# A change to a kernel

A Trainium2 kernel in Tile for eight cores. Each change is traced through the code before it is run; then its result is given, and at the end why.

## The inputs

From the reference program:

~~~python
D_MODEL = 1024
BATCH = 1
SEQ = 512
DEPTH = 1
HEAD_DIM = 64
NORM_EPS = 1e-6
RWKV_HEADS = 8
RWKV_WIDTH = RWKV_HEADS * HEAD_DIM
LORA_DECAY = 64
LORA_AAA = 64
LORA_GATE = 128
RWKV_COLS = 3 * RWKV_WIDTH + LORA_DECAY + LORA_AAA + LORA_GATE
RWKV_SPLITS = (RWKV_WIDTH, 2 * RWKV_WIDTH, 3 * RWKV_WIDTH,
               3 * RWKV_WIDTH + LORA_DECAY, 3 * RWKV_WIDTH + LORA_DECAY + LORA_AAA)
RWKV_GN_EPS = 64e-5
CONV_WIDTH = 512
CONV_K = 3
CONV_COLS = 3 * CONV_WIDTH
ATTN_GROUPS = ((128, 1), (512, 4), (2048, 16))
HEADS_PER_GROUP = 4
ATTN_HEADS = HEADS_PER_GROUP * len(ATTN_GROUPS)
ATTN_WIDTH = ATTN_HEADS * HEAD_DIM
ATTN_COLS = 3 * ATTN_WIDTH
ATTN_OUT_WIDTH = HEADS_PER_GROUP * HEAD_DIM
ALIBI_MAX_EXP = 8.0
N_BRANCH = 3
GATE_COLS = N_BRANCH * D_MODEL
IN_COLS = RWKV_COLS + CONV_COLS + ATTN_COLS + GATE_COLS
IN_SPLITS = (RWKV_COLS, RWKV_COLS + CONV_COLS, RWKV_COLS + CONV_COLS + ATTN_COLS)
D_FF = ((8 * D_MODEL + 767) // 768) * 256
~~~

The reference program's inputs, by name, type and shape, before any split over the cores:

~~~text
x: bfloat16 [1, 512, 1024]
norm_mix_pre: bfloat16 [1, 1024]
norm_mix_post: bfloat16 [1, 1024]
norm_ffn_pre: bfloat16 [1, 1024]
norm_ffn_post: bfloat16 [1, 1024]
w_in: bfloat16 [1, 1024, 8704]
rwkv_mu: bfloat16 [1, 1792]
rwkv_w0: bfloat16 [1, 512]
rwkv_w_up: bfloat16 [1, 64, 512]
rwkv_a0: bfloat16 [1, 512]
rwkv_a_up: bfloat16 [1, 64, 512]
rwkv_g_up: bfloat16 [1, 128, 512]
rwkv_k_k: bfloat16 [1, 512]
rwkv_k_a: bfloat16 [1, 512]
rwkv_r_k: bfloat16 [1, 8, 64]
rwkv_ln_w: bfloat16 [1, 512]
rwkv_ln_b: bfloat16 [1, 512]
conv_w: bfloat16 [1, 3, 512]
w_branch: bfloat16 [1, 1280, 1024]
w_out: bfloat16 [1, 1024, 1024]
w_ffn_in: bfloat16 [1, 1024, 5632]
w_ffn_out: bfloat16 [1, 2816, 1024]
~~~

## The kernel

This version passes the check below. Parts that the changes do not touch are left out, as marked.

~~~python
import math
import ml_dtypes
import numpy as np
import concourse.bass as bass
from concourse import mybir
from concourse.replica_groups import get_cc_xor_peer_info
BF = mybir.dt.bfloat16
F32 = mybir.dt.float32
ACT = mybir.ActivationFunctionType
OP = mybir.AluOpType
AX = mybir.AxisListType
GROUPS = [list(range(8))]
OFF_CONV, OFF_ATT, OFF_GATE = 1792, 3328, 5632
PAD = 16
def input_shard_spec():
    ax = ("core_a", "core_b", "hbm")
    return {
        "x": (None, ax, None),
        "rwkv_w0": (None, ax),
        "rwkv_a0": (None, ax),
# ... lines 21 to 31 left out
def _tables():
# ... lines 33 to 36 left out
    for lv in range(7):
        b = 1 << lv
        m = (r // (2 * b) == c // (2 * b)) & (r % (2 * b) >= b) & (c % (2 * b) < b)
        mats.append(m.T if lv else m)
# ... lines 41 to 55 left out
    for pid in range(8):
# ... lines 57 to 59 left out
        for g in range(3):
# ... lines 61 to 65 left out
            if g == 0:
                ki, kp = (np.arange(512) // 4) * 4.0, np.arange(512) % 4
                ko = 768
            else:
                ki, kp = qi, qp
# ... lines 71 to 77 left out
            aug[pid, 3:6, ko:ko + n] = kp
# ... lines 79 to 81 left out
def kernel(tc, ins, outs):
    nc = tc.nc
    x, w_in, out = ins["x"], ins["w_in"], outs[0]
# ... lines 85 to 89 left out
    G, SP = nc.gpsimd, nc.sync
    vp = nc.vector.partition_id()
    jv = nc.vector.snap((vp % 2) * 2)
    NOSYNC = mybir.DependencyInfo(mybir.DependencyClass.NoSync, mybir.DependencyReason.DATA)
    class InOrder:
        def __init__(self, eng):
            self.eng, self.last = eng, None
        def __getattr__(self, name):
            f = getattr(self.eng, name)
            def call(*a, **kw):
                i = f(*a, **kw)
                if self.last is not None:
                    tc.add_manual_dep(i.ins, self.last.ins.name, NOSYNC, reason="issue order")
# ... lines 103 to 105 left out
    V, S, T = InOrder(nc.vector), InOrder(nc.scalar), InOrder(nc.tensor)
# ... lines 107 to 112 left out
    ):
        cur = [sb]
        def mk(shape, dt, name, **kw):
            return cur[0].tile(shape, dt, name=name, **kw)
        def mkp(shape, dt, name, **kw):
            return sb.tile(shape, dt, name=name, **kw)
        def bank(tag, shape=(128, 512), dt=F32, name="pt"):
            return ps.tile(list(shape), dt, name=name, tag=tag, bufs={"A": 4, "B": 2, "C": 2}[tag])
        mm, tr = T.matmul, T.transpose
        pending, extra, owed, held = [], [], [0], set()
# ... lines 123 to 128 left out
        def fill(n, ev=1):
            owed[0] = min(owed[0], 0) + n
            fresh = set()
            while owed[0] > 0:
                for lst, k in ((pending, 0), (extra, 0), (extra, 1)):
                    if len(lst) > k and lst[k] not in fresh and (ev > 0 or lst[k] not in held):
                        break
                else:
                    short.append((int(owed[0]), len(pending), len(extra)))
                    return
                g = lst[k]
                if g in held:
                    held.discard(g)
                    ev -= 1
                n = advance(lst, k)
                if n is None:
                    held.add(g)
                    fresh.add(g)
                elif n is True:
                    fresh.add(g)
                else:
                    owed[0] -= n
        short = []
        def require(g):
            while g in extra:
                held.discard(extra[0])
                advance(extra)
        def need(g):
            for lst in (pending, extra):
# ... lines 158 to 169 left out
        SP.dma_start(out=x_own[:], in_=x[0])
# ... lines 171 to 173 left out
        for n, nm in enumerate(["norm_mix_pre", "norm_mix_post", "norm_ffn_pre", "norm_ffn_post"]):
            (SP if n % 2 else nc.scalar).dma_start(out=gn[n * 8:(n + 1) * 8, :], in_=ins[nm][0].rearrange("(k p) -> k p", p=128))
        SP.dma_start(out=w_lora[:], in_=w_in[0, :, 1536:1792].rearrange("(k p) c -> p k c", p=128))
        pid = SP.partition_id()
        hd = SP.snap(pid // 2)
        jj = SP.snap(pid % 2)
        for n in range(3):
            SP.dma_start(out=w_rkv[:, :, n], in_=w_in[0, :, bass.ds(pid * 64 + n * 512, 64)].rearrange("(k p) c -> p k c", p=128))
        mu_b = mk([128, 3, 64], BF, "mu_b")
        SP.dma_start(out=mu_b[:], in_=ins["rwkv_mu"][:, 0:1536].rearrange("o (n c) -> o n c", n=3)[:, :, bass.ds(pid * 64, 64)]
                     .to_broadcast([128, 3, 64]))
        mu_c = mk([128, 2], BF, "mu_c")
        SP.dma_start(out=mu_c[:], in_=ins["rwkv_mu"][0, 1536:1792].rearrange("(n p) -> p n", n=2))
        ident, sut, sui = cbf[:, 0], cbf[:, 1], cbf[:, 2]
        w_za = mk([128, 128], BF, "w_za")
# ... lines 189 to 197 stand in the diff
            nm = ["rwkv_k_k", "rwkv_k_a", "rwkv_r_k", "rwkv_ln_w", "rwkv_ln_b"][n]
            src = ins[nm][0] if nm == "rwkv_r_k" else ins[nm][:]
            return SP.dma_start(out=prm[:, n, :], in_=src.to_broadcast([128, 64]))
        param(0)
        param(1)
        mhalf = mkp([128, 4], F32, "mhalf")
        G.memset(mhalf[:], -0.5)
        ones_bf = mkp([128, 128], BF, "ones_bf")
        G.memset(ones_bf[:], 1.0)
        ones_f = mkp([128, 128], F32, "ones_f")
        G.memset(ones_f[:], 1.0)
        Hs = [mk([128, 4, PAD + 512], BF, f"H{n}") for n in range(2)]
        for n in range(2):
            G.memset(Hs[n][:, :, 0:PAD], 0.0)
# ... lines 212 to 214 left out
        G.memset(Z[:, :, 0:PAD], 0.0)
# ... lines 216 to 220 left out
        V.tensor_copy(out=identf[:], in_=ident[0:64, 0:64])
        tp = bank("A", (128, 8, 64), BF)
        for k in range(8):
            tr(tp[:, k], x_own[:, k * 128:(k + 1) * 128], ident[0:64, 0:64])
        gps = bank("A", (128, 32), BF)
        tr(gps[:], gn[:], ident[0:32, 0:32])
        gcol = mkp([128, 32], F32, "gcol")
        def gb(n):
            return gcol[:, n * 8:(n + 1) * 8].unsqueeze(2).to_broadcast([128, 8, 64])
        ssa = mk([64, 1], F32, "ssa")
        V.tensor_tensor(ssa[:], ss0[:, 0:1], ss0[:, 1:2], OP.add)
        ssb0 = mk([64, 1], F32, "ssb0")
        V.tensor_scalar(ssb0[:], ssa[:], 1.0 / 1024, 1e-6, OP.mult, OP.add)
        rs0 = mk([64, 1], F32, "rs0")
        G.tensor_tensor(rs0[:], ssb0[:], mhalf[0:64, 0:1], OP.pow)
        xT = mkp([128, 8, 64], BF, "xT")
        S.copy(xT[:], tp[:])
        V.tensor_copy(out=gcol[:], in_=gps[:])
        xg0 = mk([128, 8, 64], F32, "xg0")
        V.tensor_tensor(xg0[:], tp[:], gb(0), OP.mult)
        def bcast_rows(rr, name):
            dgr = mk([64, 64], F32, name + "_dg")
            V.tensor_scalar(dgr[:], identf[:], rr, None, OP.mult)
            prb = bank("B", (128, 64))
# ... lines 245 to 248 left out
        V.tensor_tensor(h_own[:], xg0[:], rb0[:].unsqueeze(1).to_broadcast([128, 8, 64]), OP.mult)
# ... lines 250 to 257 left out
        zl = bank("A", (128, 2, 64))
# ... lines 259 to 262 left out
        S.copy(z_own[:], zl[:])
# ... lines 264 to 268 left out
        tc.add_manual_dep(gather_h(1).ins, z_sent.ins.name, NOSYNC, reason="issue order")
        def warm(n):
            pw = bank("A")
            for _ in range(n):
                mm(pw[:, 0:128], lhsT=ones_bf[:], rhs=ones_bf[:], start=True, stop=True, skip_group_check=True)
        warm(14)
        gsq = mkp([128, 8, 3], BF, "gsq")
        V.tensor_copy(out=gsq[:, :, 0], in_=ones_bf[:, 0:8])
        gsf = mkp([128, 8], F32, "gsf")
        V.tensor_tensor(gsf[:], gcol[:, 8:16], gcol[:, 8:16], OP.mult)
        V.tensor_copy(out=gsq[:, :, 1], in_=gsf[:])
# ... lines 280 to 283 left out
        G.tensor_tensor(xsq[:], xT[:], xT[:], OP.mult)
        xg = mkp([128, 8, 64], F32, "xg")
        G.tensor_tensor(xg[:], xT[:], gb(2), OP.mult)
        xg1 = mkp([128, 8, 64], F32, "xg1")
        G.tensor_tensor(xg1[:], xT[:], gb(1), OP.mult)
        sA = mkp([64, 1], F32, "sA")
        halves = mkp([64, NQ], F32, "halves")
        G.memset(halves[:], 0.0)
        for q in range(NQ):
            G.memset(halves[q * TQ:(q + 1) * TQ, q:q + 1], 1.0)
        ident32 = mkp([64, 64], F32, "ident32")
        V.tensor_scalar(ident32[:], identf[:], 32.0, None, OP.mult)
        mu_f = mk([128, 2], F32, "mu_f")
        V.tensor_copy(out=mu_f[:], in_=mu_c[:])
        omu = mk([128, 2], F32, "omu")
        V.tensor_scalar(omu[:], mu_f[:], -1.0, 1.0, OP.mult, OP.add)
        wr_f = w_rkv[:].rearrange("p k n c -> p k (n c)")
        for q in range(2):
# ... lines 302 to 307 stand in the diff
            d = SP.dma_start(out=out_, in_=in_)
            tc.add_manual_dep(d.ins, seen_i.ins.name, SYNC, reason="behind the gather")
        def cols(off, n):
            return w_in[0, :, bass.ds(off, n)].rearrange("(k p) c -> p k c", p=128)
        late(cf[:], d_cf[:, 0:386])
        late(cbf[:, 4:10], d_cbf[:, 4:10])
        w_xk = mk([128, 8, 2, 64], BF, "w_xk")
        late(w_xk[:, :, 0], cols(pid * 64 + (OFF_CONV + 1024), 64))
        late(w_xk[:, :, 1], cols(hd * 64 + (OFF_ATT + 768), 64))
        for n in range(2, 5):
# ... lines 318 to 322 left out
        SP.dma_start(out=g_up[:], in_=ins["rwkv_g_up"][0])
        w_gate = mk([128, 8, 3, 128], BF, "w_gate")
        late(w_gate[:, :, 1, :], cols(pid * 128 + (OFF_GATE + 1024), 128))
        w_att = mk([128, 8, 8, 64], BF, "w_att")
        for s, (sec, g) in enumerate([(0, 0), (0, 1), (0, 2), (1, 1), (1, 2), (2, 0), (2, 1), (2, 2)]):
            late(w_att[:, :, s, :], cols(hd * 64 + (OFF_ATT + sec * 768 + g * 256), 64))
# ... lines 329 to 331 left out
        k12 = mk([76, 2, 256], BF, "kT12")
        k0 = mk([76, 512], BF, "kT0")
        for t_, lo, hi in ((q1_[64:76].rearrange("p a b -> p (a b)"), 0, 768), (k0[64:76], 768, 1280),
                           (k12[64:76].rearrange("p a b -> p (a b)"), 1280, 1792)):
            late(t_, d_aug[bass.ds(pid, 1), :, lo:hi].rearrange("o p f -> (o p) f"))
        cvw_b = mk([64, 3], BF, "cvw_b")
        SP.dma_start(out=cvw_b[:], in_=ins["conv_w"][0].rearrange("n c -> c n"))
# ... lines 339 to 345 left out
        w_br = mkp([128, 10, 1024], BF, "w_br")
        late(w_br[:, 4:10], ins["w_branch"][0, 512:1280].rearrange("(k p) c -> p k c", p=128))
        late(w_br[:, 0:4], ins["w_branch"][0, 0:512].rearrange("(k p) c -> p k c", p=128))
        w_o = mkp([128, 8, 1024], BF, "w_o")
        late(w_o[:], ins["w_out"][0].rearrange("(k p) c -> p k c", p=128))
        def Hc(k, c, sh=0):
            return Hk(k)[:, PAD - sh + c * 128:PAD - sh + (c + 1) * 128]
        def mb(m, n=2):
            return m.unsqueeze(1).to_broadcast([128, n, 128])
        def bc(ap, n=2):
            return ap.unsqueeze(1).to_broadcast([128, n, 64])
        def bc2(ap):
            return ap.unsqueeze(2).to_broadcast([128, 2, 64])
        tts = [[mk([128, 2, 2, 128], BF, f"tt{n}_{c}") for c in range(2)] for n in range(2)]
        lts = [mk([128, 2, 128], BF, f"lt{c}") for c in range(2)]
        lms = [[mk([128, 2, 2, 128], BF, f"lm{n}_{c}") for c in range(2)] for n in range(3)]
        hsel = mk([128, 8, 2, 128], BF, "hsel")
# ... lines 363 to 369 stand in the diff
        yc_r = mk([64, 8, 32], BF, "yc_r")
        gtr = [mkp([128, 8, 64], BF, f"gtr{n}") for n in range(3)]
        def a2a(dst, src, pat, name):
            with tc.collective(replica_groups=GROUPS, shared_outs=[dst[:]], sems=1, stream=name) as cc:
                (rv,) = cc.sems
                inc = cc.remote_dma_broadcast_einops(dst[:], src[:], remote_sem=rv, rearrange=pat)
                cc.wait_inc(rv, inc, acquire=[dst[:]])
        def g_x():
            px = bank("A")
            for k in range(8):
                mm(px[:], lhsT=w_xk[:, k].rearrange("p a b -> p (a b)"), rhs=Hk(k)[:, PAD:], start=k == 0, stop=k == 7)
                yield 512
            yield None
            S.copy(k0[0:64], px[64:128])
            S.copy(xcs[:], px[0:64])
        def g_qk():
            pq = bank("A", (128, 2, 256))
            for n in range(2):
                for k in range(8):
                    mm(pq[:, n], lhsT=w_att[:, k, 2 * n:2 * n + 2].rearrange("p a b -> p (a b)"), rhs=hs_(k),
                       start=(n == 0 and k == 0), stop=(n == 1 and k == 7))
                    yield 256
            yield None
            S.activation(q1_[0:64, 0], pq[0:64, 0], ACT.Copy, scale=0.125)
# ... lines 394 to 405 stand in the diff
                for k in range(8):
                    mm(pv[:, c], lhsT=Hc(k, c), rhs=w_att[:, k, 5], start=(c == 0 and k == 0), stop=False)
                    yield 64
            for pp in range(2):
                for k in range(8):
# ... lines 411 to 417 stand in the diff
            sl = slice(pp * 128, (pp + 1) * 128)
            sA = bank("CA"[pp])
            sB = bank("CB"[pp])
            for g in range(3):
                n = 512 if g == 0 else 128
                o = sA[:] if g == 0 else sB[:, 128 * g - 128:128 * g]
                kt = k0[:] if g == 0 else k12[:, g - 1, sl]
                mo = 0 if g == 0 else 384 + 128 * g
                mm(o, lhsT=ident, rhs=amask[:, pp, mo:mo + n], start=g < 2, stop=False)
# ... lines 427 to 429 left out
            nm = mk([128, 3], F32, f"nm{pp}")
# ... lines 431 to 433 left out
            pe = pes[pp] = mk([128, 768], BF, f"pe{pp}")
            l_ = mk([128, 2], F32, f"l{pp}")
            S.activation(pe[:, 0:512], sA[:], ACT.Exp, bias=nm[:, 2:3], accum_out=l_[:, 0:1])
            S.activation(pe[:, 512:768], sB[:, 0:256], ACT.Exp, bias=nm[:, 2:3], accum_out=l_[:, 1:2])
            rls[pp] = l_
        def g_div(pp, wait):
# ... lines 440 to 442 left out
            rl = mk([128, 2], F32, f"rl{pp}")
            V.tensor_tensor(rl[:, 0:1], rls[pp][:, 0:1], rls[pp][:, 1:2], OP.add)
            V.reciprocal(rl[:, 1:2], rl[:, 0:1])
            dgs[pp] = mk([128, 128], BF, f"dg{pp}")
            V.tensor_scalar(dgs[pp][:], ident, rl[:, 1:2], None, OP.mult)
            yield True
        yc_v = yc_s[:].rearrange("p s (w q) -> p s w q", q=2)
        ptss = [None, None]
        def g_pt(pp):
            pts = ptss[pp] = mk([128, 6, 128], BF, f"pts{pp}")
            for lo, hi in ((0, 4), (4, 6)):
                pt_ps = bank("A", (128, 4, 128))
                for n in range(lo, hi):
                    mm(pt_ps[:, n - lo], lhsT=pes[pp][:, n * 128:(n + 1) * 128], rhs=dgs[pp][:], start=n == lo, stop=n == hi - 1)
                if lo == 0:
                    S.copy(pts[:, lo:hi], pt_ps[:, 0:hi - lo])
                else:
                    V.tensor_copy(out=pts[:, lo:hi], in_=pt_ps[:, 0:hi - lo])
                yield 128 * (hi - lo)
        def g_py(pp, wait):
# ... lines 463 to 473 stand in the diff
        def g_conv():
            cvw = mk([64, 3], F32, "cvw")
            V.tensor_copy(out=cvw[:], in_=cvw_b[:])
            u = mk([64, 514], F32, "u")
            G.memset(u[:, 0:2], 0.0)
            require(gx)
            p1 = bank("A")
            for k in range(8):
                mm(p1[:], lhsT=w_conv[:, k].rearrange("p a b -> p (a b)"), rhs=Hk(k)[:, PAD:], start=k == 0, stop=k == 7)
# ... lines 483 to 485 left out
            S.copy(bsb[:], p1[64:128])
# ... lines 487 to 492 left out
            G.tensor_tensor(v1[:], v1[:], v2[:], OP.add)
# ... lines 494 to 496 left out
            G.tensor_tensor(v1[:], v1[:], v3[:], OP.add)
            G.tensor_tensor(yb_s[:], v1[:].rearrange("p (s t) -> p s t", s=8),
                            bsb[:].rearrange("p (s t) -> p s t", s=8), OP.mult)
            a2a(yb_r, yb_s, "R p S t -> S p R t", "yb")
        def g_gate(n):
            pg = bank("A")
# ... lines 503 to 509 left out
            G.tensor_scalar(gts[:], tgt[:].rearrange("p (s t) -> p s t", s=8), 0.5, 0.5, OP.mult, OP.add)
            a2a(gtr[n], gts, "R p S t -> S p R t", f"gate{n}")
        def g_sq():
            pA = bank("A", (64, 1))
            for k in range(8):
                mm(pA[:], lhsT=xsq[:, k], rhs=ones_bf[:, 0:1], start=k == 0, stop=k == 7)
            yield 256
            yield None
            V.tensor_scalar(sA[:], pA[:], 1024e-6, None, OP.add)
# ... lines 519 to 522 left out
        lmx = [mk([128, 512], F32, f"lmix{n}") for n in range(2)]
        def shift_mix(n, rows_, dst):
            V.scalar_tensor_tensor(dst, Z[rows_, n, PAD - 1:PAD + 511], mu_f[rows_, n:n + 1], lmx[n][rows_], OP.mult, OP.add)
        late_gate = []
        gsb = mk([128, 4, 64], F32, "gsb")
        def g_g():
            gtm = bank("A", (128, 4, 64))
            for c in range(4):
                mm(gtm[:, c], lhsT=late_gate[0][:, c * 128:(c + 1) * 128], rhs=g_up[:], start=c == 0, stop=c == 3)
            yield 256
            yield None
            S.copy(gsb[:], gtm[:])
        rkvs = mk([128, 4, 192], F32, "rkvs")
        kk0 = mk([128, 4, 64], F32, "kk0")
        kksq = mk([128, 4, 64], F32, "kksq")
        kks = mk([128, 4], F32, "kks")
        kksm = mk([128, 4], F32, "kksm")
# ... lines 540 to 550 stand in the diff
                hf, c2 = c // 2, c % 2
                if prs[hf] is None:
                    prs[hf] = bank("B", (128, 2, 256))
                pr = prs[hf]
                for k in ks:
                    mm(pr[:, c2, 0:192], lhsT=Hc(k, c), rhs=wr_f[:, k], start=(c2 == 0 and k == 0), stop=False)
                    yield 192
                    mm(pr[:, c2, 0:192], lhsT=Hc(k, c, 1), rhs=w2[:, k], start=False, stop=(c2 == 1 and k == 7))
                    yield 192
        def kk_norm(hf):
            h2s = slice(hf * 2, hf * 2 + 2)
            pr = prs[hf]
            V.tensor_tensor(kk0[:, h2s], pr[:, :, 64:128], bc(prm[:, 0]), OP.mult)
            S.activation(kksq[:, h2s], kk0[:, h2s], ACT.Square)
            V.tensor_reduce(kks[:, h2s], kksq[:, h2s], AX.X, OP.add)
            V.tensor_scalar(kksm[:, h2s], kks[:, h2s], 1e-12, None, OP.max)
            G.tensor_tensor(kinv[:, h2s], kksm[:, h2s], mhalf[:, 0:2], OP.pow)
        def kk_scale(hf):
# ... lines 569 to 576 stand in the diff
        lwa = mk([128, 512], BF, "lwa")
        lx0 = mk([64, 512], F32, "lx0")
        shift_mix(0, slice(0, 64), lx0[:])
        S.activation(lwa[0:64], lx0[:], ACT.Tanh)
        shift_mix(0, slice(64, 128), lwa[64:128])
        for pp in range(2):
            for n in range(2):
                V.tensor_copy(out=hsel[:, n * 4:n * 4 + 4, pp], in_=Hs[n][:, :, bass.ds(jv + (PAD + pp), 128, step=4)])
        owed[0] = 0
# ... lines 586 to 592 stand in the diff
        S.activation(tz[:], za_ps[:], ACT.Tanh, scale=0.5)
        lw = mk([128, 4, 64], F32R, "lw")
        cdec = -0.5 * math.exp(-0.5)
        V.tensor_scalar(lw[:], tz[:, :, 0:64], 1.0, cdec, OP.add, OP.mult)
        need(rk[2])
        kk_norm(0)
        a_ = mk([128, 4, 64], F32, "a_")
        V.tensor_scalar(a_[:], tz[:, :, 64:128], 0.5, 0.5, OP.mult, OP.add)
        cum = bank("A", (128, 2, 4, 64))
        mm(cum[:, 1], lhsT=cf[:, 128:256].bitcast(F32R), rhs=lw[:], start=True, stop=False)
        mm(cum[:, 0], lhsT=cf[:, 0:128].bitcast(F32R), rhs=lw[:], start=False, stop=True)
        eie = mk([128, 2, 4, 64], F32, "eie")
        eni = mk([128, 4, 64], F32, "eni")
        S.activation(eie[:, 1], cum[:, 1], ACT.Exp)
        S.activation(eni[:], cum[:, 0], ACT.Exp, scale=-1.0)
        kka = mk([128, 4, 64], F32, "kka")
        V.tensor_tensor(kka[:], a_[:], eni[:], OP.mult)
        kk_scale(0)
        S.activation(lmx[1][:], Z[:, 1, PAD:], ACT.Copy, scale=omu[:, 1:2])
        lx1 = lmx[0]
        S.activation(lx1[:], Z[:, 1, PAD - 1:PAD + 511], ACT.Copy, scale=mu_f[:, 1:2])
        need(rk[3])
        zcs, plts = [None, None], [None, None]
        def z_mul(lv, hf):
            zs = mk([128, 2, 128], BF, f"zs{lv}_{hf}", tag=f"zs{hf}", bufs=2)
            V.tensor_tensor(zs[:], zcs[hf][:], mb(cbf[:, 3]), OP.mult)
# ... lines 619 to 629 stand in the diff
                c = hf * 2 + c2
                mm(zcs[hf][:, c2], lhsT=cm[:, 0, c], rhs=cm[:, 1, c], start=c2 == 0, stop=c2 == 1)
            plts[hf] = bank("A", (128, 2, 128))
            for c2 in range(2):
# ... lines 634 to 639 stand in the diff
        kan = mk([128, 4, 64], F32, "kan")
        G.tensor_scalar(kan[:], a_[:], -1.0, None, OP.add)
        G.tensor_tensor(kan[:], kan[:], bc(prm[:, 1], 4), OP.mult)
        def g_kr():
# ... lines 644 to 651 stand in the diff
            V.tensor_scalar(vmean[:], vsum[:], 1.0 / 64, None, OP.mult)
# ... lines 653 to 666 stand in the diff
            for n, (li, ri, msk) in enumerate([(2, 0, sut), (1, 3, sui), (2, 3, sui)]):
                pm = bank("A", (128, 4, 128))
                for c in range(4):
                    mm(pm[:, c], lhsT=cm[:, li, c], rhs=cm[:, ri, c], start=c == 0, stop=c == 3)
                    yield 128
                yield None
                V.tensor_tensor(mpq[:, n], pm[:], mb(msk, 4), OP.mult)
        def g_mv():
            yield True
            pmv = bank("A", (128, 4, 64))
            for c in range(4):
# ... lines 678 to 684 stand in the diff
        mixed = [mkp([128, 8, 64], F32, f"mixed{n}") for n in range(2)]
        mix01 = mkp([128, 8, 64], BF, "mix01")
        mix2 = mkp([128, 8, 64], BF, "mix2")
        pos = []
# ... lines 689 to 699 stand in the diff
                pos.extend(bank("B", (128, 4, 64)) for _ in range(2))
            order = [(m, k) for m in range(8) for k in range(8)] if last else [(m, k) for k in range(8) for m in range(8)]
            for m, k in order:
                mm(pos[m // 4][:, m % 4], lhsT=w_o[:, k, m * 128:(m + 1) * 128], rhs=src[:, k],
                   start=(first and m % 4 == 0 and k == 0), stop=(last and m % 4 == 3 and k == 7))
                yield 64
        def g_mix():
            for _ in range(3):
                yield True
            require(gates[0])
            pb1 = bank("A", (128, 8, 64))
            yield from g_branch(pb1, 4, 8)
# ... lines 712 to 738 stand in the diff
            for c2 in range(2):
                tcur = tts[(lv + 1) % 2][hf][:, c2]
                mm(zc[:, c2], lhsT=lms[(lv - 1) // 2][hf][:, (lv - 1) % 2, c2], rhs=tcur[:, 0], start=c2 == 0, stop=c2 == 1)
            zz[hf] = mk([128, 2, 128], BF, f"zs{lv}_{hf}", tag=f"zs{hf}", bufs=2)
            if hf == 0:
                S.copy(zz[hf][:], zc[:])
            else:
                V.tensor_copy(out=zz[hf][:], in_=zc[:])
        def u_step(hf, lv):
            dst = tts[lv % 2]
            for c2 in range(2):
                told = tts[(lv + 1) % 2][hf][:, c2, 1] if lv else ident
                if lv < 6:
                    mm(tps[hf][:, c2, 0], lhsT=told, rhs=zz[hf][:, c2], start=False, stop=False, skip_group_check=True)
                mm(tps[hf][:, c2, 1], lhsT=zz[hf][:, c2], rhs=told, start=False, stop=c2 == 1, skip_group_check=True)
            lo = 0 if lv < 6 else 1
            if hf == 0:
                S.copy(dst[hf][:, :, lo:2], tps[hf][:, :, lo:2])
            else:
                V.tensor_copy(out=dst[hf][:, :, lo:2], in_=tps[hf][:, :, lo:2])
        def t_init(hf):
            tps[hf] = bank("B", (128, 2, 2, 128))
            mm(tps[hf][:].rearrange("p c n s -> p (c n) s"), lhsT=ident, rhs=ident.unsqueeze(1).to_broadcast([128, 4, 128]),
               start=True, stop=False, skip_group_check=True)
        gram_l(0)
        zz[0] = z_mul(0, 0)
        levels(0)
        fill(1600, 0)
        t_init(0)
        kk_scale(1)
        u_step(0, 0)
        fill(3500)
        z_step(0, 1)
        fill(500)
# ... lines 773 to 782 stand in the diff
        for c in range(4):
            mm(dps[:, c], lhsT=lw[:, c].bitcast(F32), rhs=cf[:, 384:386], start=c == 0, stop=c == 3)
        dd = mk([64, 4, 2], F32, "dd")
        S.activation(dd[:], dps[:], ACT.Exp)
        V.tensor_tensor(fsc[:], dd[:, 0:3, 0], dd[:, 1:4, 1], OP.mult)
        sgl = mk([128, 512], BF, "sgl")
        for i in range(5):
            z_step(0, i + 2)
            if i == 1:
                S.activation(lmx[1][:], lx1[:], ACT.Tanh, scale=0.5)
                G.tensor_scalar(sgl[:], lmx[1][:], 0.5, 0.5, OP.mult, OP.add)
                late_gate.append(sgl)
                pending.append(w_g)
            u_step(1, i)
            fill(1100, 1)
            u_step(0, i + 2)
# ... lines 799 to 815 stand in the diff
        ypss = [None] * 2
# ... lines 817 to 841 stand in the diff
                mm(yps[:, c2], lhsT=mpq[:, 2, hf * 2 + c2], rhs=v_tm[:, hf * 2 + c2], start=c2 == 0, stop=False)
            for c2 in range(2):
                mm(yps[:, c2], lhsT=mpq[:, 1, hf * 2 + c2], rhs=wu[:, hf * 2 + c2, 64:128], start=False, stop=False)
        def y_outer(c, stop):
            mm(ypss[c // 2][:, c % 2], lhsT=ft[:, c - 1], rhs=st[:, c - 1], start=False, stop=stop)
        def y_norm(hf):
            h2s = slice(hf * 2, hf * 2 + 2)
            S.activation(ysq[:, h2s], ypss[hf][:], ACT.Square)
            V.tensor_reduce(yvar[:, h2s], ysq[:, h2s], AX.X, OP.add)
            V.tensor_scalar(yvt[:, h2s], yvar[:, h2s], 1.0 / 64, 64e-5, OP.mult, OP.add)
            V.tensor_tensor(yl[:, h2s], ypss[hf][:], lng[:, h2s], OP.mult)
            G.tensor_tensor(yrs[:, h2s], yvt[:, h2s], mhalf[:, 0:2], OP.pow)
        def y_out(hf):
            h2s = slice(hf * 2, hf * 2 + 2)
# ... lines 856 to 865 stand in the diff
        b2 = mk([128, 4, 64], F32, "b2", tag="bb", bufs=2)
        G.tensor_tensor(b2[:], b1[:], kp[:], OP.mult)
        bs = mk([128, 4], F32, "bs")
        V.tensor_reduce(bs[:], b2[:], AX.X, OP.add)
        b3 = mk([128, 4, 64], F32, "b3", tag="bb", bufs=2)
        G.tensor_tensor(b3[:], rkvs[:, :, 128:192], bs[:].unsqueeze(2).to_broadcast([128, 4, 64]), OP.mult)
        b4 = mk([128, 4, 64], F32, "b4", tag="bb", bufs=2)
        G.tensor_tensor(b4[:], b3[:], bc(prm[:, 4], 4), OP.add)
        solve(0)
        u_step(1, 5)
        need(w_g)
        G.tensor_tensor(bong[:], b4[:], gsb[:], OP.mult)
        G.tensor_tensor(lng[:], gsb[:], bc(prm[:, 3], 4), OP.mult)
        fill(1000, 2)
        z_step(1, 6)
        state(0)
        fill(500, 0)
        carry(1, [1])
        fill(600, 1)
# ... lines 885 to 887 left out
        fill(900, 1)
        solve(1)
        y_outer(1, True)
        fill(900, 0)
# ... lines 892 to 894 left out
        fill(900, 0)
# ... lines 896 to 898 left out
        fill(900, 0)
        y_outer(3, True)
        y_t(0)
        fill(700, 0)
        y_norm(1)
        require(conv)
        pending += [g_score(0), g_score(1), g_div(0, 3), g_pt(0), g_div(1, 0), g_pt(1), g_py(0, 1), g_py(1, 0)]
        fill(1400, 2)
        y_out(1)
        fill(1400, 2)
        fill(1200, 2)
        y_t(1)
        ya_r = mk([64, 8, 64], BF, "ya_r")
        a2a(ya_r, ya_s, "R p S t -> S p R t", "ya")
        to_yt(yt[:, 4:8], yb_r)
        extra.append(g_mix())
        while pending or extra:
            fill(1200, 3)
        print("SHORT", short)
        for b in range(2):
            for j in range(2):
                src = yc_r[:].rearrange("p (h b j) (w q) -> p h b j w q", b=2, j=2, q=2)
                dst = yt[b * 64:(b + 1) * 64, 8:10].rearrange("p h (w j q) -> p h w j q", j=2, q=2)
                V.tensor_copy(out=dst[:, :, :, j], in_=src[:, :, b, j])
        pb2 = bank("A", (128, 8, 64))
# ... lines 924 to 926 left out
        for _ in g_branch(pb2, 8, 10):
            pass
        V.tensor_tensor(mix2[:], pb2[:], gtr[2][:], OP.mult)
# ... lines 930 to 948 left out
        for n in range(2):
            SP.dma_start(out=w_f1[:, :, n * 352:(n + 1) * 352],
                         in_=ins["w_ffn_in"][0, :, bass.ds(pid * 352 + n * 2816, 352)].rearrange("(k p) c -> p k c", p=128))
        w_f2 = mk([128, 3, 1024], BF, "w_f2")
        SP.dma_start(out=w_f2[:, 0:2], in_=ins["w_ffn_out"][0, 0:256, :].rearrange("(k p) c -> p k c", p=128))
        SP.dma_start(out=w_f2[0:96, 2], in_=ins["w_ffn_out"][0, 256:352, :])
# ... lines 955 to 967 left out
        def tb(ap):
            return ap.unsqueeze(1).to_broadcast([128, 8, ap.shape[1]])
        pS = bank("A", (64, 3))
        pB = bank("A", (64, 1))
# ... lines 972 to 976 left out
        V.tensor_scalar(s1[:], pS[:, 0:1], 1.0 / 1024, 1e-6, OP.mult, OP.add)
        r1 = small("r1")
        G.tensor_tensor(r1[:], s1[:], mhalf[0:64, 0:1], OP.pow)
        colsum(pB, xog, gsq[:, :, 0:1], range(4, 8))
        sC = small("sC")
        V.tensor_reduce(sC[:], pS[:, 1:3], AX.X, OP.add)
# ... lines 983 to 985 left out
        for n in range(2):
            ks = slice(n * 4, n * 4 + 4)
            V.tensor_tensor(ogg[:, ks], pos[n][:], g12[:, ks].unsqueeze(2).to_broadcast([128, 4, 64]), OP.mult)
# ... lines 989 to 991 left out
        V.scalar_tensor_tensor(u1[:], sC[:], r1[:], sB[:], OP.mult, OP.add)
        u2 = small("u2")
        V.scalar_tensor_tensor(u2[:], u1[:], r1[:], sA[:], OP.mult, OP.add)
        r2 = small("r2")
        G.tensor_tensor(r2[:], u2[:], mhalf[0:64, 0:1], OP.pow)
# ... lines 997 to 1000 left out
        def pre(q):
            V.tensor_tensor(hh[q][:], ogg[:, :, tqs(q)], tb(rb1[:, tqs(q)]), OP.mult)
            V.tensor_tensor(hh2[q][:], hh[q][:], xg[:, :, tqs(q)], OP.add)
# ... lines 1004 to 1016 left out
        for n in range(2):
            ks = slice(n * 4, n * 4 + 4)
            V.tensor_tensor(og[:, ks], pos[n][:], gcol[:, 8 + n * 4:12 + n * 4].unsqueeze(2).to_broadcast([128, 4, 64]), OP.mult)
# ... lines 1020 to 1024 left out
        V.tensor_copy(out=r1w[:], in_=pr1[:])
# ... lines 1026 to 1028 left out
        def ffn_in(q):
            for m in range(3):
                n = rows[m]
                pf = bank("A", (128, 2, 8, TQ))
# ... lines 1033 to 1039 left out
                V.scalar_tensor_tensor(sg[0:n], th[0:n], 1.0, pf[0:n, 0], OP.add, OP.mult)
                V.scalar_tensor_tensor(acts[q][0:n, m], sg[0:n], 0.5, pf[0:n, 1], OP.mult, OP.mult)
        def to_tokens(dst, src):
            for k in range(8):
                j = k // 2
                mm(dst[j * TQ:(j + 1) * TQ, k % 2], lhsT=src[:, k], rhs=ident, start=k % 2 == 0, stop=k % 2 == 1)
        def residual(q):
            pt_ = bank("C", (128, 2, 128))
            to_tokens(pt_, og[:, :, tqs(q)])
            V.scalar_tensor_tensor(x1[:, q], pt_[:].rearrange("p a b -> p (a b)"), r1w[:, q:q + 1], x_tok[:, q], OP.mult, OP.add)
        frs = [None] * NQ
        def ffn_out(q):
            fo = mk([128, 8, 8, TQ], BF, f"fo{q}")
            for mp in range(4):
# ... lines 1054 to 1060 left out
                if mp % 2 == 0:
                    S.copy(dst, pfo[:])
# ... lines 1063 to 1069 left out
        def reduce(q):
            pz = bank("A", (128, 8, TQ))
            for r in range(8):
                mm(pz[:], lhsT=ident, rhs=frs[q][:, r], start=r == 0, stop=r == 7)
# ... lines 1074 to 1076 left out
            V.tensor_tensor(fg[:], pz[:], gcol[:, 24:32].unsqueeze(2).to_broadcast([128, 8, TQ]), OP.mult)
            pN = bank("A", (TQ, 1))
            for k in range(8):
                mm(pN[:], lhsT=sq[:, k], rhs=ones_bf[:, 0:1], start=k == 0, stop=k == 7)
            s3 = mk([TQ, 1], F32, f"s3{q}")
            V.tensor_scalar(s3[:], pN[:], 1.0 / 1024, 1e-6, OP.mult, OP.add)
            r3 = mk([TQ, 1], F32, f"r3{q}")
            G.tensor_tensor(r3[:], s3[:], mhalf[0:TQ, 0:1], OP.pow)
            fts[q] = bank("B", (128, 2, 128))
# ... lines 1086 to 1088 left out
        def finish(q):
            xo = mk([128, 256], BF, f"xo{q}")
            V.scalar_tensor_tensor(xo[:], fts[q][:].rearrange("p a b -> p (a b)"), r3s[q][:], x1[:, q], OP.mult, OP.add)
            XO = XOs[q]
            with tc.collective(replica_groups=GROUPS, shared_outs=[XO[:]], sems=1, stream=f"xo{q}") as cc:
                (rv,) = cc.sems
                engines = [mybir.EngineType.Pool, mybir.EngineType.SP] + [mybir.EngineType.Activation] * q
                for arm in tc.SwitchCoreId(engines):
# ... lines 1097 to 1104 left out
                    if r == 0:
                        cc.wait_inc(rv, sum(bin(to_first(n).peer_dma_mask).count("1") for n in range(8)), acquire=[XO[:]])
                        for j in range(4):
                            dst = out[0, :, j * 256:(j + 1) * 256].rearrange("(r q t) c -> q t r c", r=8, q=NQ)[q]
                            (nc.scalar if q and j >= 2 else SP).dma_start(out=dst, in_=XO[j * TQ:(j + 1) * TQ])
# ... lines 1110 to 1121 left out
~~~

## The check

Each version is built for the chip and then run in the instruction-level simulator with its race detector on. The run must end, and the outputs must be finite and agree with the reference within bounds. A version can fail by a data race, a semaphore race, a deadlock, NaN or inf, wrong values, a read of memory that it has not written, or a refusal by the build. The simulator fills memory that was never written with NaN and refuses most reads of bytes that still belong to an earlier tile. Tile gives a tile its slot at its first write; tiles of one tag take their slots in the order in which the code first writes them, while other ready work may be reordered; a deadlock over slots is found when the kernel is built. The race detector takes semaphore waits and drains, with what follows from them, as order. Queue order serves between TensorE's matmuls and transposes, except in the row-tile case below; on another engine it does not order a compute instruction's write after an earlier compute instruction's read, whatever the distance. It also counts as data races, when nothing orders them, two engines on one PSUM bank and 32-partition quadrant, reads included; two matmuls from different row tiles of one tiling mode into one bank and quadrant; and two Pool instructions in which different Q7 cores both read or both write the same 16 partitions, the cores being counted from each operand's start partition. A wait on an engine's compute instruction covers its earlier compute instructions. Most reads of SBUF or PSUM bytes last written under another tensor's name are refused, padding included.

## Change 1, to the kernel above

~~~diff
--- before.py
+++ after.py
@@ -189,9 +189,10 @@
         G.memset(w_za[:], 0.0)
         SP.dma_start(out=w_za[0:64, 0:64], in_=ins["rwkv_w_up"][0])
         SP.dma_start(out=w_za[64:128, 64:128], in_=ins["rwkv_a_up"][0])
-        za0 = mk([1, 128], BF, "za0")
-        SP.dma_start(out=za0[:, 0:64], in_=ins["rwkv_w0"][:])
-        SP.dma_start(out=za0[:, 64:128], in_=ins["rwkv_a0"][:])
+        za0 = mk([128, 128], BF, "za0")
+        G.memset(za0[:], 0.0)
+        SP.dma_start(out=za0[0:1, 0:64], in_=ins["rwkv_w0"][:])
+        SP.dma_start(out=za0[0:1, 64:128], in_=ins["rwkv_a0"][:])
         cf = mkp([128, 386], F32, "cf")
         prm = mk([128, 5, 64], BF, "prm")
         def param(n):
@@ -302,6 +303,15 @@
             ks = slice(q * 4, q * 4 + 4)
             V.tensor_tensor(w2[:, ks], wr_f[:, ks], mu_b[:].rearrange("p n c -> p (n c)").unsqueeze(1).to_broadcast([128, 4, 192]), OP.mult)
             V.tensor_tensor(wr_f[:, ks], wr_f[:, ks], w2[:, ks], OP.subtract)
+        cm = mk([128, 4, 4, 128], BF, "cm")
+        st = mk([128, 3, 64], BF, "st")
+        gt = mk([128, 2, 128], BF, "gt")
+        ft = mk([128, 3, 128], BF, "ft")
+        ya_tm = mk([128, 5, 64], BF, "ya_tm")
+        vat = mk([128, 9, 64], BF, "vat")
+        V.memset(cm[64:128], 0.0)
+        for t_ in (st[64:128], gt[:], ft[64:128], ya_tm[:], vat[:, 8]):
+            V.memset(t_, 0.0)
         seen = mk([128, 1], BF, "seen")
         seen_i = V.tensor_copy(out=seen[:], in_=Hk(0)[:, PAD:PAD + 1])
         def late(out_, in_):
@@ -363,7 +373,6 @@
         def hs_(k):
             return hsel[:, k].rearrange("p a b -> p (a b)")
         xcs = mk([64, 512], F32, "xcs")
-        vat = mk([128, 8, 64], BF, "vat")
         yb_s = mk([64, 8, 64], BF, "yb_s")
         yc_s = mk([64, 8, 32], BF, "yc_s")
         yb_r = mk([64, 8, 64], BF, "yb_r")
@@ -394,12 +403,12 @@
             V.tensor_scalar(q1_[0:64, 1], pq[64:128, 0], 0.125, None, OP.mult)
             S.activation(q1_[0:64, 2], pq[0:64, 1], ACT.Copy, scale=0.125)
             S.copy(k12[0:64, 0], pq[64:128, 1])
-            pk = bank("A", (64, 512))
+            pk = bank("A", (128, 512))
             for k in range(8):
-                mm(pk[:, 0:256], lhsT=w_att[:, k, 4], rhs=hs_(k), start=k == 0, stop=k == 7)
+                mm(pk[:, 0:256], lhsT=w_att[:, k, 4:6].rearrange("p a b -> p (a b)"), rhs=hs_(k), start=k == 0, stop=k == 7)
                 yield 256
             yield None
-            S.copy(k12[0:64, 1], pk[:, 0:256])
+            S.copy(k12[0:64, 1], pk[0:64, 0:256])
         def g_v():
             pv = bank("A", (128, 8, 64))
             for c in range(4):
@@ -411,7 +420,7 @@
                     mm(pv[:, 4 + 2 * pp:6 + 2 * pp], lhsT=hsel[:, k, pp], rhs=w_att[:, k, 6:8], start=False, stop=(pp == 1 and k == 7))
                     yield 128
             yield None
-            S.copy(vat[:], pv[:])
+            S.copy(vat[:, 0:8], pv[:])
         pes, dgs, rls = [None, None], [None, None], [None, None]
         def g_score(pp):
             require(qk)
@@ -463,11 +472,11 @@
             for _ in range(wait):
                 yield True
             require(vs)
-            py = bank("A", (64, 128))
+            py = bank("A", (128, 128))
             for n in range(6):
                 vi = n if n < 4 else 4 + 2 * pp + (n - 4)
-                mm(py[:], lhsT=vat[:, vi], rhs=ptss[pp][:, n], start=n == 0, stop=n == 5)
-            V.tensor_copy(out=yc_v[:, :, :, pp], in_=py[:].rearrange("p (s w) -> p s w", s=8))
+                mm(py[:], lhsT=vat[:, vi:vi + 2].rearrange("p a b -> p (a b)"), rhs=ptss[pp][:, n], start=n == 0, stop=n == 5)
+            V.tensor_copy(out=yc_v[:, :, :, pp], in_=py[0:64].rearrange("p (s w) -> p s w", s=8))
             if pp == 1:
                 a2a(yc_r, yc_s, "R p S t -> S p R t", "yc")
             yield 768
@@ -540,11 +549,10 @@
         kinv = mk([128, 4], F32, "kinv")
         kp = mk([128, 4, 64], F32, "kp")
         kkn = mk([128, 4, 64], F32, "kkn")
-        a_tm = mk([128, 4, 128], BF, "a_tm")
-        bkr = mk([128, 3, 4, 64], BF, "bkr")
+        aab = mk([128, 4, 192], BF, "aab")
+        kr_ = mk([128, 4, 128], BF, "kr_")
         v_tm = mk([128, 4, 64], BF, "v_tm")
         vsum = mk([128, 4], F32, "vsum")
-        cm = mk([64, 4, 4, 128], BF, "cm")
         prs = [None, None]
         def g_rkv(cs, ks):
             for c in cs:
@@ -569,8 +577,8 @@
             h2s = slice(hf * 2, hf * 2 + 2)
             S.copy(rkvs[:, h2s], prs[hf][:, :, 0:192])
             V.tensor_tensor(kkn[:, h2s], kk0[:, h2s], bc2(kinv[:, h2s]), OP.mult)
-            V.scalar_tensor_tensor(a_tm[:, h2s, 0:64], kkn[:, h2s], -1.0, eie[:, 1, h2s], OP.mult, OP.mult)
-            V.tensor_tensor(bkr[:, 0, h2s], kka[:, h2s], kkn[:, h2s], OP.mult)
+            V.scalar_tensor_tensor(aab[:, h2s, 64:128], kkn[:, h2s], -1.0, eie[:, 1, h2s], OP.mult, OP.mult)
+            V.tensor_tensor(aab[:, h2s, 0:64], kka[:, h2s], kkn[:, h2s], OP.mult)
         rk = [g_rkv(range(4), range(4))] + [g_rkv([c], range(4, 8)) for c in range(4)]
         pending += rk
         S.activation(lmx[0][:], Z[:, 0, PAD:], ACT.Copy, scale=omu[:, 0:1])
@@ -586,7 +594,7 @@
         fill(3000)
         za_ps = bank("A", (128, 4, 128))
         for c in range(4):
-            mm(za_ps[:, c], lhsT=ones_bf[0:1, :], rhs=za0[:], start=c == 0, stop=False)
+            mm(za_ps[:, c], lhsT=ones_bf[:], rhs=za0[:], start=c == 0, stop=False)
         for c in range(4):
             mm(za_ps[:, c], lhsT=lwa[:, c * 128:(c + 1) * 128], rhs=w_za[:], start=False, stop=c == 3)
         tz = mk([128, 4, 128], F32, "tz", tag="tgt", bufs=2)
@@ -619,11 +627,11 @@
             return zs
         def gram_t(hf):
             h2s = slice(hf * 2, hf * 2 + 2)
-            pab = bank("A", (64, 2, 2, 128), BF)
+            pab = bank("A", (128, 2, 128), BF)
             for c2 in range(2):
-                tr(pab[:, 0, c2], a_tm[:, hf * 2 + c2, 0:64], ident)
-                tr(pab[:, 1, c2], bkr[:, 0, hf * 2 + c2], ident)
-            V.tensor_copy(out=cm[:, 0:2, h2s], in_=pab[:])
+                tr(pab[:, c2], aab[:, hf * 2 + c2, 0:128], ident)
+            V.tensor_copy(out=cm[0:64, 1, h2s], in_=pab[0:64])
+            V.tensor_copy(out=cm[0:64, 0, h2s], in_=pab[64:128])
         def gram_l(hf):
             zcs[hf] = bank("C", (128, 2, 128))
             for c2 in range(2):
@@ -634,6 +642,9 @@
                 c = hf * 2 + c2
                 mm(plts[hf][:, c2], lhsT=cm[:, 1, c], rhs=cm[:, 0, c], start=c2 == 0, stop=c2 == 1)
         need(rk[4])
+        gx = g_x()
+        extra.append(gx)
+        fill(1500, 0)
         gram_t(0)
         kk_norm(1)
         S.activation(eie[:, 0], cum[:, 0], ACT.Exp)
@@ -644,8 +655,8 @@
             yield True
             G.tensor_scalar(kan[:], kan[:], 1.0, None, OP.add)
             G.tensor_tensor(kp[:], kan[:], rkvs[:, :, 64:128], OP.mult)
-            G.tensor_tensor(bkr[:, 1], kp[:], eni[:], OP.mult)
-            G.tensor_tensor(bkr[:, 2], rkvs[:, :, 0:64], eie[:, 0], OP.mult)
+            G.tensor_tensor(kr_[:, :, 0:64], kp[:], eni[:], OP.mult)
+            G.tensor_tensor(kr_[:, :, 64:128], rkvs[:, :, 0:64], eie[:, 0], OP.mult)
             yield None
             V.tensor_reduce(vsum[:], rkvs[:, :, 128:192], AX.X, OP.add)
             vmean = mk([128, 4], F32, "vmean")
@@ -653,14 +664,13 @@
             G.tensor_tensor(v_tm[:], rkvs[:, :, 128:192], vmean[:].unsqueeze(2).to_broadcast([128, 4, 64]), OP.subtract)
             for _ in range(4):
                 yield True
-            pkr = bank("A", (64, 2, 4, 128), BF)
+            pkr = bank("A", (128, 4, 128), BF)
             for c in range(4):
-                tr(pkr[:, 0, c], bkr[:, 1, c], ident)
-                tr(pkr[:, 1, c], bkr[:, 2, c], ident)
-                yield 256
-            yield None
-            S.copy(cm[:, 2], pkr[:, 0])
-            V.tensor_copy(out=cm[:, 3], in_=pkr[:, 1])
+                tr(pkr[:, c], kr_[:, c], ident)
+                yield 128
+            yield None
+            V.tensor_copy(out=cm[0:64, 2], in_=pkr[0:64])
+            V.tensor_copy(out=cm[0:64, 3], in_=pkr[64:128])
             yield True
         mpq = mk([128, 3, 4, 128], BF, "mpq")
         def g_mpq():
@@ -678,7 +688,7 @@
                 mm(pmv[:, c], lhsT=mpq[:, 0, c], rhs=v_tm[:, c], start=c == 0, stop=c == 3)
             yield 256
             yield None
-            S.copy(a_tm[:, :, 64:128], pmv[:])
+            S.copy(aab[:, :, 128:192], pmv[:])
         w_g, w_mv = g_g(), g_mv()
         gates = [g_gate(n) for n in range(3)]
         yt = mkp([128, 10, 64], BF, "yt")
@@ -689,11 +699,11 @@
         def to_yt(dst, src):
             for b in range(2):
                 V.tensor_copy(out=dst[b * 64:(b + 1) * 64], in_=src[:, b::2])
-        def g_branch(pbk, k0_, k1_):
-            for m in range(8):
+        def g_branch(pbk, k0_, k1_, m0=0, m1=8):
+            for m in range(m0, m1):
                 for k in range(k0_, k1_):
-                    mm(pbk[:, m], lhsT=w_br[:, k, m * 128:(m + 1) * 128], rhs=yt[:, k],
-                       start=(m == 0 and k == k0_), stop=(m == 7 and k == k1_ - 1))
+                    mm(pbk[:, m - m0], lhsT=w_br[:, k, m * 128:(m + 1) * 128], rhs=yt[:, k],
+                       start=(m == m0 and k == k0_), stop=(m == m1 - 1 and k == k1_ - 1))
                     yield 64
         def g_project(src, first, last):
             if first:
@@ -712,27 +722,29 @@
             to_yt(yt[:, 0:4], ya_r)
             yield None
             V.tensor_tensor(mixed[1][:], pb1[:], gtr[1][:], OP.mult)
-            pb0 = bank("A", (128, 8, 64))
-            yield from g_branch(pb0, 0, 4)
-            yield None
             for q in range(2):
                 ms = slice(q * 4, q * 4 + 4)
-                V.tensor_tensor(mixed[0][:, ms], pb0[:, ms], gtr[0][:, ms], OP.mult)
+                pb0 = bank("A", (128, 4, 64))
+                yield from g_branch(pb0, 0, 4, q * 4, q * 4 + 4)
+                yield None
+                V.tensor_tensor(mixed[0][:, ms], pb0[:], gtr[0][:, ms], OP.mult)
                 V.tensor_tensor(mix01[:, ms], mixed[0][:, ms], mixed[1][:, ms], OP.add)
+        fill(1000, 0)
         kr, mpqs = g_kr(), g_mpq()
         pending += [kr, mpqs, w_mv]
-        gx, qk, vs = g_x(), g_qk(), g_v()
+        qk, vs = g_qk(), g_v()
         conv = g_conv()
-        extra += [gx, conv, qk, gates[1], gates[0], vs, g_sq(), gates[2]]
+        extra += [conv, qk, gates[1], gates[0], vs, g_sq(), gates[2]]
         owed[0] = 0
         tps = [None] * 2
         zz = [None] * 2
+        masked = [None]
         def levels(hf):
             V.tensor_tensor(lms[0][hf][:], plts[hf][:].unsqueeze(1).to_broadcast([128, 2, 2, 128]),
                             cbf[:, 4:6].unsqueeze(2).to_broadcast([128, 2, 2, 128]), OP.mult)
             S.copy(lts[hf][:], plts[hf][:])
             for n in range(1, 3):
-                G.tensor_tensor(lms[n][hf][:], lts[hf][:].unsqueeze(1).to_broadcast([128, 2, 2, 128]),
+                masked[0] = G.tensor_tensor(lms[n][hf][:], lts[hf][:].unsqueeze(1).to_broadcast([128, 2, 2, 128]),
                                 cbf[:, 4 + 2 * n:6 + 2 * n].unsqueeze(2).to_broadcast([128, 2, 2, 128]), OP.mult)
         def z_step(hf, lv):
             zc = bank("C", (128, 2, 128))
@@ -773,10 +785,11 @@
         gram_t(1)
         u_step(0, 1)
         fill(900, 0)
-        G.tensor_tensor(lx1[:], lx1[:], lmx[1][:], OP.add)
         gram_l(1)
         zz[1] = z_mul(0, 1)
         levels(1)
+        lx_i = G.tensor_tensor(lx1[:], lx1[:], lmx[1][:], OP.add)
+        tc.add_manual_dep(lx_i.ins, masked[0].ins.name, NOSYNC, reason="issue order")
         t_init(1)
         fsc = mk([64, 3], F32, "fsc")
         dps = bank("A", (64, 4, 2))
@@ -799,17 +812,13 @@
             z_step(1, i + 1)
             fill(1100, 1)
         tfin = tts[0]
-        st = mk([64, 3, 64], BF, "st")
         wu = mk([128, 4, 128], BF, "wu")
-        gt = mk([64, 2, 64], BF, "gt")
-        ft = mk([64, 3, 128], BF, "ft")
         ysq = mk([128, 4, 64], F32, "ysq")
         yvar = mk([128, 4], F32, "yvar")
         yvt = mk([128, 4], F32, "yvt")
         yl = mk([128, 4, 64], F32, "yl")
         yrs = mk([128, 4], F32, "yrs")
         yn = mk([128, 4, 64], F32, "yn")
-        ya_tm = mk([128, 4, 64], BF, "ya_tm")
         ya_s = mk([64, 8, 64], BF, "ya_s")
         bong = mk([128, 4, 64], F32, "bong")
         lng = mk([128, 4, 64], F32, "lng")
@@ -817,25 +826,25 @@
         def solve(hf):
             xps = bank("B", (128, 2, 128))
             for c2 in range(2):
-                mm(xps[:, c2], lhsT=tfin[hf][:, c2, 1], rhs=a_tm[:, hf * 2 + c2], start=c2 == 0, stop=c2 == 1)
+                mm(xps[:, c2], lhsT=tfin[hf][:, c2, 1], rhs=aab[:, hf * 2 + c2, 64:192], start=c2 == 0, stop=c2 == 1)
             V.tensor_copy(out=wu[:, hf * 2:hf * 2 + 2], in_=xps[:])
         def state(c):
-            hp = bank("B", (64, 64))
-            mm(hp[:], lhsT=bkr[:, 1, c], rhs=v_tm[:, c], start=True, stop=False)
-            mm(hp[:], lhsT=bkr[:, 0, c], rhs=wu[:, c, 64:128], start=False, stop=c == 0)
+            hp = bank("B", (128, 64))
+            mm(hp[:], lhsT=kr_[:, c], rhs=v_tm[:, c], start=True, stop=False)
+            mm(hp[:], lhsT=aab[:, c, 0:128], rhs=wu[:, c, 64:128], start=False, stop=c == 0)
             if c:
                 mm(hp[:], lhsT=gt[:, c - 1], rhs=st[:, c - 1], start=False, stop=True)
-            V.tensor_scalar(st[:, c], hp[:], fsc[:, c:c + 1], None, OP.mult)
+            V.tensor_scalar(st[0:64, c], hp[0:64], fsc[:, c:c + 1], None, OP.mult)
         def carry(cg, cfs):
-            g_ps = bank("A", (64, 64))
-            mm(g_ps[:], lhsT=ident[0:64, 0:64], rhs=ident[0:64, 0:64], start=True, stop=False)
-            mm(g_ps[:], lhsT=wu[:, cg, 0:64], rhs=bkr[:, 0, cg], start=False, stop=True)
-            S.copy(gt[:, cg - 1], g_ps[:])
-            f_ps = bank("A", (64, len(cfs), 128))
+            g_ps = bank("A", (128, 64))
+            mm(g_ps[:], lhsT=ident, rhs=ident[:, 0:64], start=True, stop=False)
+            mm(g_ps[:], lhsT=wu[:, cg], rhs=aab[:, cg, 0:64], start=False, stop=True)
+            S.copy(gt[0:64, cg - 1, 0:64], g_ps[0:64])
+            f_ps = bank("A", (128, len(cfs), 128))
             for n, c in enumerate(cfs):
-                mm(f_ps[:, n], lhsT=ident[0:64, 0:64], rhs=cm[:, 3, c], start=n == 0, stop=False)
-                mm(f_ps[:, n], lhsT=wu[:, c, 0:64], rhs=mpq[:, 1, c], start=False, stop=n == len(cfs) - 1)
-            S.copy(ft[:, cfs[0] - 1:cfs[-1]], f_ps[:])
+                mm(f_ps[:, n], lhsT=ident, rhs=cm[:, 3, c], start=n == 0, stop=False)
+                mm(f_ps[:, n], lhsT=wu[:, c], rhs=mpq[:, 1, c], start=False, stop=n == len(cfs) - 1)
+            S.copy(ft[0:64, cfs[0] - 1:cfs[-1]], f_ps[0:64])
         def y_inner(hf):
             yps = ypss[hf] = bank("A", (128, 2, 64))
             for c2 in range(2):
@@ -856,10 +865,11 @@
             V.tensor_tensor(yn[:, h2s], yl[:, h2s], bc2(yrs[:, h2s]), OP.mult)
             V.tensor_tensor(ya_tm[:, h2s], yn[:, h2s], bong[:, h2s], OP.add)
         def y_t(hf):
-            pya = bank("B", (64, 256), BF)
+            pya = bank("B", (128, 256), BF)
             for c2 in range(2):
-                tr(pya[:, c2 * 128:(c2 + 1) * 128], ya_tm[:, hf * 2 + c2], ident)
-            V.tensor_copy(out=ya_s[:, hf * 4:hf * 4 + 4], in_=pya[:].rearrange("p (s t) -> p s t", s=4))
+                c = hf * 2 + c2
+                tr(pya[:, c2 * 128:(c2 + 1) * 128], ya_tm[:, c:c + 2].rearrange("p c d -> p (c d)"), ident)
+            V.tensor_copy(out=ya_s[:, hf * 4:hf * 4 + 4], in_=pya[0:64].rearrange("p (s t) -> p s t", s=4))
         need(w_mv)
         b1 = mk([128, 4, 64], F32, "b1", tag="bb", bufs=2)
         G.tensor_tensor(b1[:], rkvs[:, :, 0:64], bc(prm[:, 2], 4), OP.mult)
~~~

### Trace

1. Hunks in order.
 - `za0` goes from [1,128] to [128,128], with a Pool memset and two row DMAs.
 - `cm`, `st`, `gt`, `ft`, `ya_tm` and `vat` are made early, at 128 partitions, with VectorE zeroing; the old declarations go.
 - `pk` becomes 128 rows, with `w_att[:, k, 4:6]`.
 - `vat` has nine slots; `py` becomes 128 rows.
 - `a_tm` and `bkr` become `aab` [128,4,192] and `kr_` [128,4,128].
 - The `za_ps` seed contracts over 128 rows.
 - `gram_t` and `g_kr` use packed transposes.
 - `gx` is appended earlier, with `fill(1500, 0)` and `fill(1000, 0)`.
 - `g_branch` takes an m range; `pb0` becomes two four-column tiles.
 - The `lx1` add moves behind `levels(1)`, with a manual dependency.
 - `solve`, `state`, `carry` and `y_t` get full-size operands.

2. `za0`. `G.memset(za0[:], 0.0)` writes all 128 rows and the DMAs then replace row 0, columns 0:64 and 64:128. The product with `ones_bf[:]` sums 128 rows, of which 127 are zero, so each output row is row 0 as before. Memset and DMA overlap in bytes, so Tile orders them by semaphore. The Pool operand starts at partition 0.

3. Layout of `aab`. `kk_scale` writes b (`kka*kkn`) to 0:64 and a to 64:128; `g_mv` writes 128:192. The old `a_tm` was [a, mv], and `solve` now reads `aab[..., 64:192]`, the same pair. For hf=0, c2=0, `tr(pab[:, c2], aab[:, 0, 0:128], ident)` puts b in rows 0:63 and a in rows 64:127. Columns 128:192 are not yet written and are not read here. The copies send `pab[0:64]` to `cm` index 1 and `pab[64:128]` to index 0; the old order was a at 0 and b at 1. The halves agree.

4. `kr_`. k is in 0:64 and r in 64:128. `pkr[0:64]` goes to `cm[0:64, 2]` and `pkr[64:128]` to index 3, as before. `pkr` is 4*128*2 = 1024 bytes per partition, inside one bank. The copies out of rows 64:127 have one PSUM input and no second SBUF input, so the VectorE quadrant hazard in the Trainium skill's VectorE page, which needs two SBUF inputs, does not arise.

5. Are rows 64:127 of `cm` ever unwritten when read? `mm(zcs[hf][:, c2], lhsT=cm[:, 0, c], rhs=cm[:, 1, c])` contracts over 128 rows. `V.memset(cm[64:128], 0.0)` covers all four sections and chunks under that name, and later writes touch only 0:64. The added terms are 0 times 0.

6. `state`. c=0: `kr_[:, 0]` gives hp rows 0:63 = k^T v and rows 64:127 = r^T v; `aab[:, 0, 0:128]` adds b^T in rows 0:63. Only `hp[0:64]` is read. c=1: `gt[:, 0]` is [128,128] and `st[:, 0]` is [128,64]. `gt[:]` was wholly zeroed, `carry` writes its top-left 64x64, and `st[64:128]` is zero; rows 0:63 of `st[:, 0]` come from c=0. c=2 is alike with index 1. All parts of one accumulation now contract 128 rows, so no second row tile meets the bank.

7. `carry`. `ident` times `ident[:, 0:64]` gives identity in rows 0:63 and zero below. `wu[:, cg]` adds wu[:, 0:64]^T b in rows 0:63, and the wider operand is fully written by `solve`, whose copy fills 128 columns. `f_ps` sums `cm[:, 3, c]`, whose lower rows are zero, with the wu product; rows 0:63 go to `ft[0:64, ...]`. `y_outer` reads `ft[:, c-1]` and `st[:, c-1]`, whose lower halves are both zeroed.

8. `y_t(0)`, c=1, reads `ya_tm[:, 1:3]`. Slot 2 belongs to `y_out(1)`, which is written later. Is that an unwritten read? `V.memset` covers `ya_tm[:]`, five slots, so zeros or real values are read, and only `pya[0:64]` is used. c=3 reads slots 3 and 4; slot 4 stays zero. The overlap of `y_out(1)` with the earlier TensorE read is tracked by Tile and gets a semaphore.

9. `py`. vi runs 0..3, then 4,5 or 6,7. The last read is `vat[:, 7:9]`; slot 8 is zeroed and 0:8 come from `S.copy(vat[:, 0:8], pv[:])` after `require(vs)`. Rows 0:63 are as before. In `pk`, rows 64:127 hold section 5's product and are dropped. Both outputs fit one bank.

10. Tag A and the early `gx`. At `fill(1500, 0)`, `cum` holds one A slot, its last reader being `S.activation(eie[:, 0], cum[:, 0], ...)` after `gram_t(0)`. With owed at zero the fill issues three 512 steps of `px`; if owed was negative, fewer. `pab` is a third slot, released by VectorE copies in the same function. `fill(1000, 0)` adds about two more steps; if all eight end, the `yield None` puts `gx` in `held` and the fill returns through `short`. `plts[0]` follows with only `px` still live. Four slots are enough there.
 Later fills draw from pending[0], extra[0] and extra[1], as before; `g_conv` still has `require(gx)`, which finds `gx` in `extra` at index 0, since `extra += [conv, ...]` appends. The body of `advance` is left out; its calls keep their form. No circular slot wait appears.

11. `gx` inputs: `Hk(k)` was already read by `rk`, `w_xk` is loaded by `late`, and `k0` and `xcs` exist earlier.

12. `pb0`. q=1: m runs 4..7 and `m - m0` is 0..3; start falls on m=4, k=0 and stop on m=7, k=3. `mixed[0][:, 4:8]` takes `pb0[:]`, [128,4,64]. The default call with pb1 and pb2 keeps m0=0, m1=8. Each half has its own tile, so the second start cannot clear the first's bits.

13. `lx_i`. Could the manual dependency close a cycle? `masked[0]` is the last Pool mask of `levels(1)`, waiting on `lts[1]`, a ScalarE copy of `plts[1]`. None of these reads `lx1`. The first reader of the sum is the Tanh at i == 1, written after it. The manual dependency follows the written order on Pool and no cycle forms.

14. Early memsets stand before `seen` on VectorE; they wait on nothing and only delay it. Space: `a_tm`+`bkr` was 2560 bytes per partition and `aab`+`kr_` is 2560; `vat` adds 128, `ya_tm` 128, `gt` 256. The rest widens partitions only, which were reserved already. The pool total cannot be formed, and the growth is small.

15. Ranking: no fault was met. The riskiest new access is the transpose of `ya_tm[:, 1:3]` in `y_t(0)` ahead of `y_out(1)`, closed by `V.memset(t_, 0.0)` over `ya_tm[:]`. What remains open is the tag A schedule through the unseen `advance`. The forecast is that the version passes.

Verdict before the run: it passes the check (chance of passing: 85 in 100).

### Result

The version passed the check.

## Why change 1 passed

A near version read memory that it had not written, or went out of bounds:

~~~text
concourse.bass_interp.WorkerFailure: Worker process crashed during simulation: 1 (exit code 1), 2 (exit code 1), 3 (exit code 1), 4 (exit code 1), 5 (exit code 1), 6 (exit code 1), 7 (exit code 1), 8 (exit code 1)
Worker 1 raised RuntimeError: Attempt to read data for sbuf tensor rkvs_350 (id: 92) accessed memory that's partially uninitialized
(The other workers' errors are in this exception's `raised`, and on stderr.)
~~~

From that version to this one:

~~~diff
--- before.py
+++ after.py
@@ -730,4 +730,5 @@
                 V.tensor_tensor(mixed[0][:, ms], pb0[:], gtr[0][:, ms], OP.mult)
                 V.tensor_tensor(mix01[:, ms], mixed[0][:, ms], mixed[1][:, ms], OP.add)
+        fill(1000, 0)
         kr, mpqs = g_kr(), g_mpq()
         pending += [kr, mpqs, w_mv]
@@ -736,5 +737,4 @@
         extra += [conv, qk, gates[1], gates[0], vs, g_sq(), gates[2]]
         owed[0] = 0
-        fill(1000, 0)
         tps = [None] * 2
         zz = [None] * 2
~~~

The deciding rule comes from the code. `g_kr` reads `rkvs[:, :, 64:128]`, all four chunks. `kk_scale(0)` fills chunks 0 and 1; chunks 2 and 3 are written only by `kk_scale(1)`, which stands after `fill(1600, 0)` and `t_init(0)`. Tile can order the read only behind writes already emitted.

`g_kr` opens with one `yield True`, and `fill` puts a generator that gives True into `fresh`, so that fill does not take it again. In the passing version `fill(1000, 0)` stands before `pending += [kr, mpqs, w_mv]` and can advance only `gx`. The later `fill(1600, 0)` uses up the `yield True`, so the body waits at least until `fill(3500)`, after `kk_scale(1)`.

The near version puts `fill(1000, 0)` after the append. That fill spends the `yield True`, and `fill(1600, 0)` then emits the body as far as its `yield None`, before `kk_scale(1)`. The message names `rkvs_350` as partially uninitialized, which fits two written chunks of four. It does not name the reader; the first read of `rkvs` in `g_kr` ahead of that `yield None` is the `kp` multiply. The body of `advance` is left out; `fill`'s handling of its results fits this account.

On a chip. No chip run of this version is shown, and a pass in the simulator leaves that open.

The trace in hindsight. The trace reached the pass through the zeroed halves and the packed layouts: steps 3, 5, 6, 8 and 9, whose reads are closed by `V.memset` and matching slices. One clause of step 10 is false, though nothing turns on it: a negative `owed` does not by itself mean fewer steps, since `fill(1500, 0)` still issues three 512 steps unless `owed` was -476 or lower. Step 10 looked at the two new fills only for bank slots and `gx`; it never asked which fill emits `g_kr`'s read of `rkvs` relative to `kk_scale(1)`, the place most easily broken. Step 10 also rested on the left-out body of `advance`. The run settles the tag A doubt of step 15, and no unwritten bytes were met in the `ya_tm[:, 1:3]` transpose.

To carry over. When a change adds a `fill` around generators paced by `yield True`, count how many fills each pending generator sees before the code that writes its inputs: an extra fill after the append can emit a read one fill too early.
